# A change to a kernel

A Trainium2 kernel in raw Bass for eight cores. Each change is traced through the code before it is run; then its result is given, and at the end why.

## The inputs

From the reference program:

~~~python
D_MODEL = 1024
BATCH = 1
SEQ = 1024
DEPTH = 1
N_META = 16
D_RNN = 1280
LRU_BLOCKS = 10
LRU_BLOCK = D_RNN // LRU_BLOCKS
CONV_WIDTH = 4
LRU_C = 8.0
N_HEADS = 8
HEAD_DIM = 128
KV_RANK = 256
IDX_HEADS = 8
IDX_DIM = 64
TOPK_MAX = 256
Q_BLOCK = 128
D_FF = 4 * D_MODEL
DEEPNORM_ALPHA = (2.0 * DEPTH) ** 0.25
DEEPNORM_BETA = (8.0 * DEPTH) ** -0.25
LN_EPS = 1e-5
NEG_INF = -1e30
IN_SPLITS = (D_RNN, D_RNN, N_HEADS * HEAD_DIM, KV_RANK, IDX_HEADS * IDX_DIM, IDX_DIM, IDX_HEADS, D_MODEL, D_MODEL)
D_IN = sum(IN_SPLITS)
kernel_name = "hybrid_rglru_dsa_gated_deepnorm"
_drawn_inputs = setup_inputs
def setup_inputs(seed: int = 0) -> dict:
    key = jax.random.key(seed)
    ks = jax.random.split(key, 32)
    f32 = jnp.float32
    def nrm(k, shape, scale):
        return jax.random.normal(k, shape, f32) * scale
    u = jax.random.uniform(ks[10], (DEPTH, D_RNN), f32, 0.9, 0.999)
    a0 = u ** (1.0 / LRU_C)
    lam = jnp.log(a0) - jnp.log1p(-a0)
    return {
        "x": nrm(ks[0], (BATCH, SEQ, D_MODEL), 1.0),
        "meta_tokens": nrm(ks[1], (N_META, D_MODEL), 1.0),
        "ln_in_g": 1.0 + nrm(ks[2], (D_MODEL,), 0.02),
        "ln_in_b": nrm(ks[3], (D_MODEL,), 0.02),
        "w_in": nrm(ks[4], (DEPTH, D_MODEL, D_IN), D_MODEL ** -0.5),
        "conv_w": nrm(ks[5], (DEPTH, CONV_WIDTH, D_RNN), CONV_WIDTH ** -0.5),
        "conv_b": nrm(ks[6], (DEPTH, D_RNN), 0.02),
        "w_rg_a": nrm(ks[7], (DEPTH, LRU_BLOCKS, LRU_BLOCK, LRU_BLOCK), LRU_BLOCK ** -0.5),
        "b_rg_a": nrm(ks[8], (DEPTH, D_RNN), 0.02),
        "w_rg_x": nrm(ks[9], (DEPTH, LRU_BLOCKS, LRU_BLOCK, LRU_BLOCK), LRU_BLOCK ** -0.5),
        "b_rg_x": nrm(ks[11], (DEPTH, D_RNN), 0.02),
        "lru_lambda": lam,
        "kv_norm_g": 1.0 + nrm(ks[12], (DEPTH, KV_RANK), 0.02),
        "w_uk": nrm(ks[13], (DEPTH, N_HEADS, KV_RANK, HEAD_DIM), KV_RANK ** -0.5),
        "w_uv": nrm(ks[14], (DEPTH, N_HEADS, KV_RANK, HEAD_DIM), KV_RANK ** -0.5),
        "w_branch_a": nrm(ks[15], (DEPTH, D_RNN, D_MODEL), D_RNN ** -0.5),
        "w_branch_b": nrm(ks[16], (DEPTH, N_HEADS * HEAD_DIM, D_MODEL), (N_HEADS * HEAD_DIM) ** -0.5),
        "w_out": nrm(ks[17], (DEPTH, D_MODEL, D_MODEL), D_MODEL ** -0.5 * DEEPNORM_BETA),
        "ln1_g": 1.0 + nrm(ks[18], (DEPTH, D_MODEL), 0.02),
        "ln1_b": nrm(ks[19], (DEPTH, D_MODEL), 0.02),
        "w_up": nrm(ks[20], (DEPTH, D_MODEL, D_FF), D_MODEL ** -0.5),
        "b_up": nrm(ks[21], (DEPTH, D_FF), 0.02),
        "w_down": nrm(ks[22], (DEPTH, D_FF, D_MODEL), D_FF ** -0.5 * DEEPNORM_BETA),
        "b_down": nrm(ks[23], (DEPTH, D_MODEL), 0.02),
        "ln2_g": 1.0 + nrm(ks[24], (DEPTH, D_MODEL), 0.02),
        "ln2_b": nrm(ks[25], (DEPTH, D_MODEL), 0.02),
    }
def setup_inputs(seed=0):
    import zlib
    import numpy as np
    out = dict(_drawn_inputs(seed))
    spreads = {}
    factors = {'meta_tokens': 3.285,
     'conv_b': 2.818,
     'b_rg_a': 200.0,
     'b_rg_x': 64.0,
     'kv_norm_g': 8.0,
     'ln1_g': 2.785,
     'ln1_b': 2.688,
     'b_up': 4.592,
     'b_down': 19.037,
     'ln2_g': 23.186,
     'ln2_b': 22.849,
     'w_rg_a': 3.266}
    for name, (base, spread) in spreads.items():
        noise = np.random.default_rng([zlib.crc32(name.encode()), seed]).standard_normal(out[name].shape)
        drawn = base * np.exp(spread * noise) if base else spread * noise
        out[name] = __import__('jax').numpy.asarray(drawn.astype(out[name].dtype))
    for name, factor in factors.items():
        out[name] = (out[name] * factor).astype(out[name].dtype)
    return out
~~~

## The kernel

This version passes the check below. Parts that the changes do not touch are left out, as marked.

~~~python
from contextlib import ExitStack
import concourse.bass as bass
from concourse import mybir
F32 = mybir.dt.float32
F32R = mybir.dt.float32r
I32 = mybir.dt.int32
BF16 = mybir.dt.bfloat16
ALU = mybir.AluOpType
ACT = mybir.ActivationFunctionType
CORES = 8
P = 128
D = 1024
KC = D // P
S = 1024
META = 16
T = S + META
NT = S // P
OWN = P // CORES
D_RNN = 1280
NB = D_RNN // P
# ... lines 21 to 23 left out
IDX_HEADS = 8
IDX_DIM = 64
N_KV = RANK + IDX_DIM + IDX_HEADS
TOPK = 256
D_FF = 4096
HALF = 512
# ... lines 30 to 36 left out
THIRD = 348
TP = 3 * THIRD
PAD = 3
PASSES = ((0, 0), (0, 1), (1, 0))
N_IN = NT + 2
ROWS = [P, META] + [P] * NT
# ... lines 43 to 47 left out
UNIT = 2048
GATE_AT = KC * P
UNITS = [("qidx", i, UNIT) for i in range(2)] + [("kv", i, KC // 2 * N_KV) for i in range(2)]
# ... lines 51 to 53 left out
FIRST_TAIL = len(UNITS)
# ... lines 55 to 58 left out
UNIT_OF = {(name, i): u for u, (name, i, _) in enumerate(UNITS)}
E_SLOTS, H_SLOTS, X_SLOTS = 3, 6, 3
H_FIRST = E_SLOTS
X_FIRST = H_FIRST + H_SLOTS
KV_FIRST = X_FIRST + X_SLOTS
G_FIRST = KV_FIRST + 2
SLOTS = G_FIRST + 2
EARLY_UNITS = [u for u, (name, _, _) in enumerate(UNITS) if name in ("qidx", "q", "g")]
TAIL_SLOTS = [0, 1] + [H_FIRST + s for s in range(H_SLOTS)] + [E_SLOTS - 1]
def slot_of(u):
    name, i, _ = UNITS[u]
    if u in EARLY_UNITS:
        return EARLY_UNITS.index(u) % E_SLOTS
    if name == "kv":
        return KV_FIRST + i
    if name == "lru":
        return X_FIRST + i % X_SLOTS if i < NB else G_FIRST + i - NB
    return TAIL_SLOTS[(u - FIRST_TAIL) % len(TAIL_SLOTS)]
SLOT = [slot_of(u) for u in range(NU)]
LRU_SPLIT = KC * P
HIGH_ROWS = 3
IS_SPLIT = [name == "kv" or (name == "lru" and i < NB) for name, i, _ in UNITS[:FIRST_TAIL]]
POOL_LOW = [(name, i) in (("kv", 0), ("lru", 0)) for name, i, _ in UNITS[:FIRST_TAIL]]
ACC_UNITS = {"q0": ("q", 0, 2), "q1": ("q", 2, 2), "g0": ("g", 0, 2), "g1": ("g", 2, 2), "g2": ("g", 4, 1),
             "ga0": ("ga", 0, 2), "ga1": ("ga", 2, 2), "gb0": ("gb", 0, 2), "gb1": ("gb", 2, 2),
# ... lines 84 to 86 left out
    return [("acc", name, i) for i in range(ACC_UNITS[name][2])]
def prob_rounds(k):
    chunks = list(range(1, k + 2)) + [0]
    return [chunks[c:c + 4] for c in range(0, len(chunks), 4)]
# ... lines 91 to 106 stand in the diff
    jobs += acc("wo") + [("turn", "x1", m) for m in range(2)]
    for t in range(8):
        jobs += acc(f"up{t}") + ([("turn", "ff", t - 1)] if t else [])
    return jobs + [("turn", "ff", 7)] + acc("dn")
JOBS = tail_jobs()
TAIL_SPLIT = [UNIT_OF[n, i] for n, i, _ in UNITS[FIRST_TAIL:] if n in ("ba", "bb", "wo", "up", "dn")]
ACC_JOBS = [n for n, j in enumerate(JOBS) if j[0] == "acc"]
# ... lines 114 to 140 left out
def refine_rsqrt(dve, var, sd, rs, tmp):
    dve.reciprocal(rs, sd)
    dve.drain()
    dve.scalar_tensor_tensor(out=tmp, in0=rs, scalar=rs, in1=var, op0=ALU.mult, op1=ALU.mult)
    dve.drain()
    dve.tensor_scalar(tmp, tmp, -0.5, 1.5, ALU.mult, ALU.add)
    dve.drain()
# ... lines 148 to 160 stand in the diff
        return es.enter_context(nc.sbuf_tensor(name, shape, dt))
    def sem(name):
        return nc.alloc_semaphore(name=name)
    ident = sb("ident", [P, P])
    unit_row = sb("unit_row", [P, NT, HEADS, OWN], BF16)
    par = sb("par", [P, len(PARAMS), NB])
    rate = sb("rate", [P, NB])
# ... lines 168 to 179 left out
    var, sd, scale, tmp = (sb(n, [P, N_IN + 2]) for n in ("var", "sd", "scale", "tmp"))
# ... lines 181 to 192 left out
        at = -(-nc.sbuf_base // 32) * 32
        sb(name, [P, columns])
        return at
    def at_columns(name, base, first, columns, dt=F32):
        return nc.alloc_sbuf_tensor_at(name, [P, columns], dt, offset=base + 4 * first)[:, :]
    B = PAD + TP + 1
    ht = region("ht_region", 2 * KC * TP)
    work = region("work_region", 9 * B)
    lru_at = region("lru_region", 4 * KC // 2 * N_KV + KC * P + 2 * P + KC * P)
    early_at = region("early_region", E_SLOTS * UNIT + 2 * B - UNIT)
# ... lines 203 to 207 left out
    x1, res = at_columns("x1", hTo_at, 0, D), at_columns("res", hTo_at, D, D)
# ... lines 209 to 211 left out
    KVW = KC // 2 * N_KV
    XW = KC * P + 2 * P
    x_first = [4 * KVW, 0, XW + KC * P]
# ... lines 215 to 227 left out
    hsel = at_columns("hsel", hsel_at, 0, NB * P).rearrange("p (b n) -> p b n", b=NB)
# ... lines 229 to 237 left out
    scores = at_columns("scores", select_at, 0, T)
    q_tok = at_columns("q_tok", select_at, 0, IDX_HEADS * P).rearrange("p (h n) -> p h n", h=IDX_HEADS)
    sq_out = at_columns("sq_out", select_at, T, RANK)
    junk = nc.alloc_sbuf_tensor_at("junk", [P, T], BF16, offset=select_at + 4 * T)[:, :]
    gain = at_columns("gain", hsel_at, 0, D)
# ... lines 243 to 251 stand in the diff
    at += UNIT
    qT = at_columns("qT", ht, at, D).rearrange("p (h n) -> p h n", h=HEADS)
    oT = [at_columns(f"oT{p}", base, first, D, F32R).rearrange("p (h n) -> p h n", h=HEADS)
          for p, (base, first) in enumerate(((ht, at), (work, 2 * D)))]
# ... lines 256 to 260 left out
    tanh_b = at_columns("tanh_b", q_at, 0, D)
    ln1_b = at_columns("ln1_b", q_at, 0, D)
    bias_raw = at_columns("bias_raw", q_at, D, HALF)
    bias_pair = at_columns("bias_pair", q_at, D + HALF, HALF, F32R)
# ... lines 265 to 271 stand in the diff
    hs = [at_columns(f"hs{p}", at, 0, NB * P, F32R).rearrange("p (b n) -> p b n", b=NB)
          for p, at in enumerate((select_at, hsel_at))]
    mixed = at_columns("mixed", work, 4 * D, D)
    ff = [at_columns(f"ff{n}", work, 8 * D + HALF * n, HALF) for n in range(2)]
    mixT = [at_columns(f"mixT{p}", work, D * p, D, F32R).rearrange("p (c n) -> p c n", c=KC) for p in range(2)]
# ... lines 277 to 279 left out
    ps = es.enter_context(nc.psum_tensor("ps", [P, 8, HALF], F32))
# ... lines 281 to 287 left out
    ps_x = ps[:, 0:3, 0:THIRD]
    ps_gate = ps[:, 3:6, 0:THIRD]
    def thirds(ap):
        return ap.rearrange("p (c n) -> p c n", c=3)
# ... lines 292 to 298 left out
    par_loaded, gain_loaded, shift_loaded, kv_g_loaded, pos_loaded, core_loaded = (sem(n) for n in (
# ... lines 300 to 304 left out
    lam_neg, lam_exp, lam_plus, lam_log, rate_ready = (sem(n) for n in (
# ... lines 306 to 312 left out
    cbias_ready, logits, relu_ready, summed = (sem(n) for n in ("cbias_ready", "logits", "relu_ready", "summed"))
    (x_done, x_evicted, conv_done, r_done, r_ready, i_done, i_ready, x_gated, decayed,
     folded, root_ready, driven, selected) = (sem(n) for n in (
         "x_done", "x_evicted", "conv_done", "r_done", "r_ready", "i_done", "i_ready", "x_gated", "decayed", "folded", "root_ready", "driven", "selected"))
    mask_ready = sem("mask_ready")
    tail_high, tail_lowered, x_low, hs_high, hs_low = (sem(n) for n in (
        "tail_high", "tail_lowered", "x_low", "hs_high", "hs_low"))
    conv_begun = sem("conv_begun")
# ... lines 321 to 328 left out
    mixed_ready, x1_ready, var1, sd1, stored = (sem(n) for n in (
# ... lines 330 to 333 left out
        return sum(name not in ("lru", "kv") for name, _, _ in UNITS[:u + 1])
    def wait_slot(eng, u):
        before = [v for v in range(u) if SLOT[v] == SLOT[u]]
        name, i, _ = UNITS[u]
        if name == "lru" and 1 <= i < X_SLOTS:
            eng.wait_ge(kv_done, CHUNKS)
        elif not before and H_FIRST <= SLOT[u] < X_FIRST:
            eng.wait_ge(x_done, NB)
        elif before and name == "lru":
            b = UNITS[before[-1]][1]
            eng.wait_ge(*((x_done, b + 1) if b < 2 else (i_done, b - 1)))
        elif before:
            eng.wait_ge(u_used, uses_of(before[-1]))
            if SLOT[u] == E_SLOTS - 1 and u >= FIRST_TAIL:
                eng.wait_ge(selected, NB)
    def wait_low(eng, u):
        count = sum(IS_SPLIT[v] and POOL_LOW[v] == POOL_LOW[u] for v in range(u + 1))
        eng.wait_ge(u_low_pool if POOL_LOW[u] else u_low_dve, count)
# ... lines 352 to 359 left out
    def wait_loaded(eng, u):
        eng.wait_ge(u_loaded[SLOT[u]], 16 * loads_of(u))
    def split_high(act, u):
        wait_loaded(act, u)
        act.activation(high(u), raw(u)[:, 0:split_columns(u)], ACT.Copy).then_inc(u_high, 1)
    def split_low(eng, u):
        eng.wait_ge(u_high, sum(IS_SPLIT[:u + 1]))
# ... lines 367 to 370 left out
    def unit_ahead(n):
        p = ACC_JOBS.index(n) + AHEAD
        if AHEAD + 2 <= p < len(ACC_JOBS):
            _, name, i = JOBS[ACC_JOBS[p]]
            family, first, _ = ACC_UNITS[name]
            if UNIT_OF[family, first + i] in TAIL_SPLIT:
                return UNIT_OF[family, first + i]
        return None
    def tail_split_high(act, u):
        m = TAIL_SPLIT.index(u)
        wait_loaded(act, u)
# ... lines 382 to 389 stand in the diff
        dve.tensor_tensor(tail_parts(u)[1], raw(u), f32(tail_parts(u)[0]), ALU.subtract).then_inc(tail_lowered, 1)
    def unit(name, i):
        u = UNIT_OF[name, i]
        return high(u), low(u)
    def wait_round(eng, m):
        if ROUNDS[m][0] == "g":
            eng.wait_ge(g_folded, sum(kind == "g" for kind, _ in ROUNDS[:m + 1]))
        elif ROUNDS[m][0] in SPLIT_KINDS:
            eng.wait_ge(x_low, sum(kind in SPLIT_KINDS for kind, _ in ROUNDS[:m + 1]))
        else:
            eng.wait_ge(t_evicted, sum(kind != "g" for kind, _ in ROUNDS[:m + 1]))
    def own_columns(ap):
        return ap.rearrange("p (k j) -> p k j", j=OWN)
    def round_parts(m, part=0):
        kind, n = ROUNDS[m]
# ... lines 405 to 438 left out
        return max(m for m, (kind, n) in enumerate(ROUNDS) if kind == "prob" and n[0] == k)
    def round_of_o(k):
        return ROUNDS.index(("o", k))
    def last_round(kind):
        return max(m for m, r in enumerate(ROUNDS) if r[0] == kind)
# ... lines 444 to 453 left out
    def _(sp):
        def load_unit(u):
            wait_slot(sp, u)
            sp.dma_start(raw(u), io["weights"][u, :, 0:UNITS[u][2]]).then_inc(u_loaded[SLOT[u]], 16)
# ... lines 458 to 471 left out
        sp.dma_start(par[:, :, :], io["lru_params"]).then_inc(par_loaded, 16)
# ... lines 473 to 476 left out
        late = {("dn", 4): ("ln2_g", ln2_g), ("dn", 8): ("ln2_b", ln2_b)}
        for u in range(FIRST_LRU, NU):
            if UNITS[u][:2] in late:
                const, dst = late[UNITS[u][:2]]
                sp.wait_ge(mixed_ready, 2)
                sp.dma_start(dst, io[const].partition_broadcast(P)).then_inc(late_loaded[const], 16)
            load_unit(u)
        sp.wait_ge(stored, 32)
    @block.gpsimd
    def _(pool):
        pool.dma_start(kv_g, io["kv_norm_g"].partition_broadcast(P)).then_inc(kv_g_loaded, 16)
        pool.dma_start(qpos[:, :], io["qpos"]).then_inc(pos_loaded, 16)
# ... lines 489 to 504 left out
    def _(act):
        def moments(n):
            rows, c = slice(0, ROWS[n]), slice(n, n + 1)
# ... lines 508 to 516 left out
        def input_high(n):
# ... lines 518 to 521 left out
            act.activation(dst, turned_input(n), ACT.Copy).then_inc(h_high, 1)
# ... lines 523 to 529 left out
        def kv_roots(j):
# ... lines 531 to 534 left out
            act.activation(kv_sd[0:n, j, 1:2], k_mv[0:n, j, 1:2], ACT.Sqrt, bias=eps[0:n, :]).then_inc(kv_sd_ready, 1)
        def key_high(j):
            at, n = key_chunk(j)
            act.wait_ge(k_turned, j + 3)
            act.activation(kT2[0][:, at:at + n], ps_key[:, 0:n], ACT.Copy).then_inc(k_high, 1)
        def query_high():
            act.wait_ge(u_used, uses_of(UNIT_OF["qidx", 1]))
            act.activation(r32(q_tok[:, :, 0:IDX_DIM]), ps_qidx.rearrange("p (h n) -> p h n", h=IDX_HEADS),
                           ACT.Copy).then_inc(qidx_high, 1)
        def query_stack(m):
            act.wait_ge(k_turned, m + 1)
            act.activation(qs[:, 4 * m:4 * m + 4, :], ps_key.rearrange("p (h n) -> p h n", n=P),
                           ACT.Copy).then_inc(qs_ready, 1)
        def early_evict(e):
            name = EARLY_ACCS[e]
            family, first, parts = ACC_UNITS[name]
            act.wait_ge(u_used, uses_of(UNIT_OF[family, first + parts - 1]))
            own, t = (q_own if family == "q" else g_own), int(name[-1])
            w = min(HALF, (D if family == "q" else D_RNN) - HALF * t)
            act.activation(own[:, HALF * t:HALF * t + w], ps_early[:, 0:w], ACT.Copy).then_inc(early_read, 1)
        act.dma_start(gain, io["ln_in_g"].partition_broadcast(P)).then_inc(gain_loaded, 16)
        act.dma_start(shift_in, io["ln_in_b"].partition_broadcast(P)).then_inc(shift_loaded, 16)
        act.wait_ge(eps_ready, 1)
        act.activation(warm[:, :], eps[:, :], ACT.Sqrt)
        for n in range(-LEAD, N_IN + 5):
# ... lines 560 to 569 left out
            if n in (1, 2):
# ... lines 571 to 573 left out
                act.activation(w_widx[:, KC // 2 * i:KC // 2 * i + KC // 2, :], raw(u).rearrange(
                    "p (c n) -> p c n", n=N_KV)[:, :, RANK + IDX_DIM:N_KV], ACT.Copy).then_inc(widx_raw, 1)
# ... lines 576 to 587 left out
        for h in range(IDX_HEADS):
# ... lines 589 to 591 left out
            if h >= 2:
                act.wait_ge(summed, h - 1)
            act.activation(relu[h % 2][:, 0:2 * THIRD].rearrange("p (c n) -> p c n", c=2), ps[:, 3:5, 0:THIRD], ACT.Relu)
            act.activation(relu[h % 2][:, 2 * THIRD:T], ps[:, 5, 0:T - 2 * THIRD], ACT.Relu).then_inc(relu_ready, 1)
        def tail_job(n):
# ... lines 597 to 600 left out
            if kind == "acc" and i == ACC_UNITS[name][2] - 1 and name in ACC_BY_ACT:
# ... lines 602 to 605 left out
                elif name[:2] == "up":
# ... lines 607 to 610 left out
                    dst, src, func = ff[t % 2], ff[t % 2], ACT.Square
                else:
                    dst, func, by = tanh_b[:, HALF * t:HALF * t + HALF], ACT.Tanh, 0.5
                    act.wait_ge(turned, last_round("q") + 1)
                act.activation(dst, src, func, scale=by).then_inc(acc_by_act, 1)
# ... lines 616 to 621 stand in the diff
                    if name == "prob" and i[0] >= 2 and i[1] == 0:
                        act.wait_ge(weighed, i[0] - 1)
                    for src, dst in round_parts(m):
                        last = act.activation(dst, src, ACT.Copy, scale=0.5 if name == "mixed" else 1.0)
                    last.then_inc(t_evicted, 1)
                elif i == 2:
                    act.wait_ge(g_folded, 3)
                    act.wait_ge(mask_ready, 1)
                    act.activation(hs[0], hsel, ACT.Copy).then_inc(hs_high, 1)
                if name == "mixed" and i == 1:
                    act.wait_ge(mixed_ready, 2)
                    act.wait_ge(late_loaded["mlp_bias"], 32)
                    act.activation(bias_pair[0:2 * BIAS_GAP, :], bias_raw[0:2 * BIAS_GAP, :], ACT.Copy).then_inc(bias_high, 1)
                    for const, dst in (("ln1_g", ln1_g), ("ln1_b", ln1_b)):
                        act.dma_start(dst, io[const].partition_broadcast(P)).then_inc(late_loaded[const], 16)
            elif kind == "score":
                k = name
                pieces, w = score_pieces(k)
# ... lines 640 to 645 stand in the diff
            elif kind == "weigh":
                k = name
                act.wait_ge(weighed, k + 1)
                act.wait_ge(inv_ready, k + 1)
# ... lines 650 to 655 stand in the diff
                act.wait_ge(var1, v)
# ... lines 657 to 714 stand in the diff
        dve.memset(zeros[:, :, :], 0.0)
        dve.drain()
        for p in range(2):
            last = dve.tensor_copy(hT[p][:, :, T:TP], zeros[:, :, :])
# ... lines 719 to 721 left out
        def normalise(n):
            rows, c = slice(0, ROWS[n]), slice(n, n + 1)
# ... lines 724 to 733 left out
            dve.scalar_tensor_tensor(out=out, in0=xin[n % X_RING][rows, :], scalar=scale[rows, c], in1=shift_in[rows, :],
                                     op0=ALU.mult, op1=ALU.add).then_inc(h_ready, 1)
# ... lines 736 to 771 left out
        for n in range(-LEAD, N_IN + 5):
# ... lines 773 to 782 left out
            if n == 0:
                dve.wait_ge(id_ready, 1)
                dve.tensor_copy(unit_row[:, :, :, :], own_columns(ident[:, :]).unsqueeze(2).broadcast_to(
                    [P, NT, HEADS, OWN])).then_inc(rows_ready, 1)
                dve.tensor_tensor(pick[:, :], ident[:, 0:BIAS_ROWS], ident[:, BIAS_GAP:BIAS_GAP + BIAS_ROWS],
                                  ALU.add).then_inc(pick_ready, 1)
            if n == 2:
# ... lines 790 to 792 left out
                dve.tensor_scalar(widx[:, :], ps_key[:, 0:IDX_HEADS], IDX_SCALE, None, ALU.mult).then_inc(widx_ready, 1)
# ... lines 794 to 797 left out
        for h in range(IDX_HEADS):
            dve.wait_ge(relu_ready, h + 1)
            dve.drain()
            dve.scalar_tensor_tensor(out=scores, in0=relu[h % 2], scalar=widx[:, h:h + 1],
                                     in1=cbias if h == 0 else scores, op0=ALU.mult, op1=ALU.add).then_inc(summed, 1)
            if h == IDX_HEADS - 3:
                split_low(dve, UNIT_OF["lru", 1])
        dve.memset(x_pad[:, 0:PAD], 0.0).then_inc(zeroed, 1)
# ... lines 806 to 821 left out
        def select_bit():
            bit = bits_left.pop()
            dve.tensor_scalar(junk, scores, f32(sel["cand"][:, 0:1]), 0.0, ALU.is_ge, ALU.add,
                              accum_out=sel["count"][:, :])
            dve.drain()
            dve.tensor_scalar(sel["less"][:, :], sel["count"][:, :], sel["rank"][:, 0:1], float(bit), ALU.is_lt, ALU.mult)
            dve.drain()
            dve.scalar_tensor_tensor(out=sel["cand"][:, :], in0=sel["cand"][:, :], scalar=bit >> 1, in1=sel["less"][:, :],
                                     op0=ALU.bitwise_xor, op1=ALU.bitwise_xor)
            dve.drain()
        above, equal = junk, scores
        def mask_above():
            dve.tensor_tensor(sel["thr"][:, :], f32(sel["cand"][:, :]), sel["sign"][:, :], ALU.mult)
            dve.tensor_scalar(scores, scores, sel["sign"][:, 0:1], None, ALU.mult)
            dve.drain()
            dve.tensor_scalar(above, scores, sel["thr"][:, 0:1], 0.0, ALU.is_gt, ALU.add, accum_out=sel["count"][:, :])
            dve.drain()
            dve.tensor_scalar(equal, scores, sel["thr"][:, 0:1], None, ALU.is_equal)
            dve.tensor_scalar(sel["left"][:, :], sel["count"][:, :], -1.0, float(TOPK), ALU.mult, ALU.add)
            dve.drain()
        def mask_ties():
            dve.tensor_tensor_scan(order, equal, equal, 0.0, ALU.add, ALU.max)
            dve.drain()
            dve.scalar_tensor_tensor(out=equal, in0=order, scalar=sel["left"][:, 0:1], in1=equal, op0=ALU.is_le,
                                     op1=ALU.mult)
            dve.drain()
        def mask_write():
            dve.tensor_tensor(order, above, equal, ALU.add)
            dve.drain()
            dve.tensor_scalar(order, order, -1.0, -NEG, ALU.add, ALU.mult)
            dve.drain()
            dve.tensor_tensor(maskb[:, 0:T], order, maskb[:, 0:T], ALU.min).then_inc(mask_ready, 1)
        def column(name, b):
            return par[:, PARAMS.index(name), b:b + 1]
        dve.wait_ge(core_loaded, 16)
        core = dve.value_load(core_id[0:1, 0:1], min_val=0, max_val=CORES - 1)
        def convolve(b):
            dve.wait_ge(conv_begun, b + 1)
# ... lines 860 to 881 stand in the diff
                dve.bn_stats(stats[:, v, e, :], rows[:, HALF * e:HALF * e + HALF])
            dve.drain()
            dve.bn_aggr(mv[:, N_IN + v, :], stats[:, v, :, :])
            dve.drain()
            dve.tensor_tensor(var[:, c], mv[:, N_IN + v, 1:2], eps[:, :], ALU.add).then_inc(var1, 1)
# ... lines 887 to 892 left out
            for e in range(2):
                half = slice(HALF * e, HALF * e + HALF)
                dve.scalar_tensor_tensor(out=out[:, half], in0=rows[:, half], scalar=scale[:, c], in1=shift_of[1][:, half],
                                         op0=ALU.mult, op1=ALU.add).then_inc(x1_ready, 1)
        def two_banks(ap):
            return ap.rearrange("p (b n) -> p b n", b=2)
        def tail_job(n):
# ... lines 900 to 903 left out
            if kind == "acc" and i == ACC_UNITS[name][2] - 1 and name in ACC_BY_DVE:
                dve.wait_ge(u_used, acc_end(name))
                banks = ps[:, ACC_BANKS[name][0]:ACC_BANKS[name][-1] + 1, :]
                if name == "ba":
                    dve.wait_ge(acc_by_act, ACC_BY_ACT.index("ga1") + 1)
                    dve.scalar_tensor_tensor(out=two_banks(y_a), in0=two_banks(tanh_a), scalar=1.0, in1=banks, op0=ALU.add,
                                             op1=ALU.mult).then_inc(acc_by_dve, 1)
                elif name == "bb":
                    dve.wait_ge(acc_by_act, ACC_BY_ACT.index("gb1") + 1)
                    for e in range(2):
                        half = slice(HALF * e, HALF * e + HALF)
# ... lines 915 to 919 left out
                        dve.tensor_tensor(mixed[:, half], mixed[:, half], y_a[:, half], ALU.add).then_inc(mixed_ready, 1)
                elif name == "wo":
                    dve.scalar_tensor_tensor(out=two_banks(res), in0=two_banks(h_own[:, :]), scalar=ALPHA, in1=banks,
                                             op0=ALU.mult, op1=ALU.add).then_inc(acc_by_dve, 1)
                    dve.drain()
                    finish_norm(0, res, ("ln1_g", ln1_g), ("ln1_b", ln1_b), x1)
                elif name == "dn":
                    dve.scalar_tensor_tensor(out=two_banks(res), in0=two_banks(x1), scalar=ALPHA, in1=banks,
                                             op0=ALU.mult, op1=ALU.add).then_inc(acc_by_dve, 1)
                    dve.drain()
                    finish_norm(1, res, ("ln2_g", ln2_g), ("ln2_b", ln2_b), x1)
            elif kind == "turn":
                if name == "g":
# ... lines 933 to 936 left out
                    dve.tensor_tensor(own, src, own, ALU.mult).then_inc(g_folded, 1)
                    if i == 2:
                        dve.wait_ge(hs_high, 1)
                        dve.tensor_tensor(hs[1], hsel, f32(hs[0]), ALU.subtract).then_inc(hs_low, 1)
                elif name in SPLIT_KINDS:
                    (src, hi), (_, lo) = round_parts(m, 0)[0], round_parts(m, 1)[0]
                    dve.wait_ge(t_evicted, sum(kind != "g" for kind, _ in ROUNDS[:m + 1]))
                    dve.scalar_tensor_tensor(out=lo, in0=src, scalar=0.5 if name == "mixed" else 1.0, in1=f32(hi),
                                             op0=ALU.mult, op1=ALU.subtract).then_inc(x_low, 1)
# ... lines 946 to 950 left out
                elif name == "c" and i == 0:
                    dve.tensor_copy(cT[:, :, T:TP], zeros[:, 0:RC, :]).then_inc(zeroed, 1)
            elif kind == "score":
# ... lines 954 to 956 left out
                dve.drain()
                dve.tensor_scalar(att_bias[:, k:k + 1], top[:, k:k + 1], -SCALE, None, ALU.mult).then_inc(biased, 1)
            elif kind == "weigh":
# ... lines 960 to 965 stand in the diff
            dve.tensor_scalar(lam_tmp[:, 5, :], lam, -1.0, None, ALU.mult)
            dve.drain()
            dve.tensor_tensor(lam_tmp[:, 0, :], lam_tmp[:, 5, :], lam, ALU.min).then_inc(lam_neg, 1)
            dve.wait_ge(lam_exp, 1)
            dve.tensor_scalar(lam_tmp[:, 2, :], lam_tmp[:, 1, :], 1.0, None, ALU.add).then_inc(lam_plus, 1)
# ... lines 971 to 982 left out
            dve.scalar_tensor_tensor(out=lam_tmp[:, 3, :], in0=lam_tmp[:, 5, :], scalar=0.0, in1=lam_tmp[:, 3, :],
                                     op0=ALU.max, op1=ALU.add)
            dve.drain()
# ... lines 986 to 1020 stand in the diff
            for n_pass, (a, b) in enumerate(PASSES):
                last = pe.matmul(out, stationary[a], moving[b], start=start and n_pass == 0, stop=stop and n_pass == 2)
            return last
        def turn_input(n):
            rows = ROWS[n]
# ... lines 1026 to 1048 left out
        def keys(j):
            at, n = key_chunk(j)
            pe.wait_ge(h_low, j + 1)
            if j == 0:
                wait_low(pe, UNIT_OF["kv", 0])
                wait_low(pe, UNIT_OF["kv", 1])
# ... lines 1055 to 1103 left out
        for n in range(N_IN + 4):
# ... lines 1105 to 1120 left out
            if n == N_IN + 2:
                pe.wait_ge(h_low, N_IN - 1)
                wait_low(pe, UNIT_OF["lru", 0])
                for c in range(EARLY_CHUNKS):
                    recurrent_input(0, c)
        def logits_of(h):
            if h == 0:
                pe.wait_ge(k_low, CHUNKS)
            else:
                pe.wait_ge(relu_ready, h)
            for p in range(2):
                for c in range(3):
                    w = min(THIRD, T - THIRD * c)
                    last = pe.matmul(ps[:, 3 + c, 0:w], qs[:, h, :], kT2[p][:, THIRD * c:THIRD * c + w],
                                     start=p == 0, stop=p == 1)
            last.then_inc(logits, 1)
        def gate(g, which):
# ... lines 1138 to 1144 stand in the diff
            for c in range(KC // 2 * half, KC // 2 * half + KC // 2):
                if b > 0 or c >= EARLY_CHUNKS:
                    last = recurrent_input(b, c)
                if b == 0:
                    logits_of(c)
            return last
# ... lines 1151 to 1186 left out
        def accumulate(name, i):
            family, first, parts = ACC_UNITS[name]
            u = UNIT_OF[family, first + i]
            if i == 0:
# ... lines 1191 to 1198 left out
                elif name in ("bb", "wo") or family == "up":
                    wait_round(pe, last_round({"bb": "expand", "wo": "mixed", "up": "x1"}[family]))
# ... lines 1201 to 1208 left out
        def turn(m, kind, n):
            if m < 2:
                pe.wait_ge(x_evicted, NB)
            elif m < EARLY_ROUNDS + 2:
                if m >= EARLY_ROUNDS:
                    pe.wait_ge(i_ready, NB)
# ... lines 1215 to 1220 left out
            if kind in ("q", "g"):
                if kind == "g":
                    pe.wait_ge(g_ready, 1)
                    pe.wait_ge(selected, min(4 * n + 4, NB))
# ... lines 1225 to 1227 left out
            elif kind == "c":
                for e, j in enumerate(c_chunks(n)):
                    rows = key_chunk(j)[1]
                    for r in range(RC):
                        last = flip(RC * e + r, ctok[0:rows, j, P * r:P * r + P], rows)
            elif kind == "absorb":
                if n == 0:
                    wait_round(pe, last_round("q"))
                    wait_loaded(pe, UNIT_OF["uk", 0])
# ... lines 1237 to 1254 left out
            elif kind == "expand":
                if n == 0:
                    wait_round(pe, last_round("o"))
                    wait_loaded(pe, UNIT_OF["uv", 0])
# ... lines 1259 to 1264 left out
            else:
# ... lines 1266 to 1268 left out
                else:
                    pe.wait_ge(mixed_ready if kind == "mixed" else x1_ready, n + 1)
                for e in range(4):
                    at = P * e if kind == "ff" else P * (4 * n + e)
                    last = flip(e, src[:, at:at + P])
            last.then_inc(turned, 1)
        def score(k):
# ... lines 1276 to 1282 stand in the diff
            else:
                pe.wait_ge(exped, k)
            pieces, w = score_pieces(k)
            for c in range(pieces):
# ... lines 1287 to 1301 left out
        def tail_job(n):
            kind, name, i = JOBS[n]
            if kind == "acc":
                accumulate(name, i)
            elif kind == "turn":
                turn(ROUND_OF[n], name, i)
            elif kind == "score":
# ... lines 1309 to 1338 stand in the diff
    import numpy as np
    v = {n: np.asarray(a) for n, a in inputs.items()}
    widths = (D_RNN, D_RNN, HEADS * P, RANK, IDX_HEADS * IDX_DIM, IDX_DIM, IDX_HEADS, D, D)
    start = [sum(widths[:n]) for n in range(len(widths) + 1)]
# ... lines 1343 to 1346 left out
    def rows(w):
# ... lines 1348 to 1356 left out
    half = IDX_HEADS * IDX_DIM // 2
# ... lines 1358 to 1382 left out
def kernel(**inputs):
# ... lines 1384 to 1390 left out
    for core in range(CORES):
# ... lines 1392 to 1395 left out
    io = {n: nc.dram_tensor(f"in_{n}", a.shape, mybir.dt.from_np(a.dtype), kind="ExternalInput").ap()
          for n, a in maps[0].items()}
    io["out"] = nc.dram_tensor("out_0", (P, D), F32, kind="ExternalOutput").ap()
# ... lines 1399 to 1402 left out
~~~

## The check

Each version is built for the chip and then run in the instruction-level simulator with its race detector on. The run must end, and the outputs must be finite and agree with the reference within bounds. A version can fail by a data race, a semaphore race, a deadlock, NaN or inf, wrong values, a read of memory that it has not written, or a refusal by the build. The simulator fills memory that was never written with NaN and refuses most reads of bytes that still belong to an earlier tile.

## Change 1, to the kernel above

~~~diff
--- before.py
+++ after.py
@@ -91,16 +91,22 @@
 def tail_jobs():
     ga0, ga1 = acc("ga0"), acc("ga1")
     jobs = [("turn", "q", m) for m in range(2)] + ga0[:1]
-    jobs += [("turn", "absorb", m) for m in range(4)] + ga0[1:]
-    jobs += [("turn", "c", m) for m in range(5)] + [("turn", "g", m) for m in range(2)] + ga1 + [("turn", "g", 2)]
+    jobs += ga0[1:] + [("turn", "absorb", m) for m in range(2)] + ga1[:1]
+    jobs += [("turn", "absorb", m) for m in range(2, 4)] + ga1[1:] + [("turn", "c", m) for m in range(5)]
     fill = acc("gb0") + acc("gb1") + acc("ba")
+    jobs += [fill.pop(0), ("late", "drive", NB - 2)]
     for s in range(NT + 3):
         jobs += [("score", s, 0)] if s < NT else []
+        jobs += [("late", "state", NB - 2)] if s == 0 else []
         jobs += [fill.pop(0)] if fill else []
         if 1 <= s <= NT:
             jobs += [("turn", "prob", (s - 1, n)) for n in range(len(prob_rounds(s - 1)))]
+        if s == 1:
+            jobs += [("late", "state", NB - 1)]
         if 2 <= s <= NT + 1:
             jobs += [("weigh", s - 2, 0)]
+        if s == 2:
+            jobs += [("turn", "g", m) for m in range(3)]
         if s >= 3:
             jobs += [("turn", "o", s - 3)]
     jobs += fill + [("turn", "expand", m) for m in range(2)] + acc("bb") + [("turn", "mixed", m) for m in range(2)]
@@ -148,13 +154,10 @@
     dve.tensor_tensor(rs, rs, tmp, ALU.mult)
     dve.drain()
 PARAMS = ("conv0", "conv1", "conv2", "conv3", "conv_b", "b_a", "b_x", "lam")
-STEPS = NB + 3
 EARLY_CHUNKS = 2
-EARLY_JOBS = {NB: range(0, 3), NB + 1: range(3, 8), NB + 2: range(8, 17)}
-EARLY_EVICTS = {NB: range(0, 2), NB + 1: range(3, 7), NB + 2: range(8, 13)}
-EARLY_ROUNDS = 14
+EARLY_ROUNDS = 11
 KEY_BITS = 31
-BITS = [(0, 0), (3, 0), (4, 0)] + [(3 - n % 2, 0) for n in range(NB - 3)] + [(0, 2), (0, 2), (0, 2)]
+BITS = [0, 3, 4] + [3 - n % 2 for n in range(NB - 4)] + [0]
 def build_program(nc, io):
     es = ExitStack()
     def sb(name, shape, dt=F32):
@@ -243,9 +246,12 @@
     kv_g = at_columns("kv_g", hsel_at, D, RANK)
     x_pad = at_columns("x_pad", work, 0, PAD + TP)
     conv = [at_columns(f"conv{n}", work, B * (1 + at), TP) for n, at in enumerate((1, 0, 2))]
-    r_gate, i_gate, hid = (at_columns(name, work, B * (4 + n), TP) for n, name in ((0, "r_gate"), (1, "i_gate"), (4, "hid")))
-    a_dec = [at_columns("a_dec0", work, B * 6, TP), at_columns("a_dec1", early_at, (E_SLOTS - 1) * UNIT, TP)]
-    th = [at_columns("th0", work, B * 7, TP), at_columns("th1", early_at, (E_SLOTS - 1) * UNIT + B, TP)]
+    conv_last = at_columns("conv_last", lru_at, x_first[2], TP)
+    r_gate, i_gate, hid = (at_columns(name, work, B * (6 + n), TP) for n, name in enumerate(("r_gate", "i_gate", "hid")))
+    a_dec = [at_columns("a_dec0", work, B * 5, TP), at_columns("a_dec1", early_at, (E_SLOTS - 1) * UNIT, TP)]
+    th = [at_columns("th0", work, B * 4, TP), at_columns("th1", early_at, (E_SLOTS - 1) * UNIT + B, TP)]
+    def conv_of(b):
+        return conv[b % 3] if b < NB - 1 else conv_last
     at = H_SLOTS * UNIT
     lat = at_columns("lat", ht, at, UNIT).rearrange("p (r k h j) -> p r k h j", r=RC, k=NT, h=HEADS)
     x1T = [at_columns(f"x1T{p}", ht, at + D * p, D, F32R).rearrange("p (c n) -> p c n", c=KC) for p in range(2)]
@@ -265,7 +271,7 @@
     cT = at_columns("cT", work, 0, RC * TP).rearrange("p (r t) -> p r t", r=RC)
     at = RC * TP
     prob = [at_columns(f"prob{n}", work, at + B * n, TP) for n in range(2)]
-    order = at_columns("order", work, at + B, T)
+    order = at_columns("order", lru_at, x_first[1], T)
     at += 2 * B
     pT = [at_columns(f"pT{n}", work, at + CHUNKS * P * n, CHUNKS * P).rearrange("p (j n) -> p j n", j=CHUNKS)
           for n in range(2)]
@@ -382,8 +388,9 @@
         if m >= HIGH_ROWS:
             act.wait_ge(u_used, uses_of(TAIL_SPLIT[m - HIGH_ROWS]))
         else:
-            act.wait_ge(x_done, NB)
-            act.wait_ge(i_done, NB - 2)
+            act.wait_ge(i_done, NB)
+            act.wait_ge(mask_ready, 1)
+            act.wait_ge(x_gated, NB)
         act.activation(tail_parts(u)[0], raw(u), ACT.Copy).then_inc(tail_high, 1)
     def tail_split_low(dve, u):
         dve.wait_ge(tail_high, TAIL_SPLIT.index(u) + 1)
@@ -616,6 +623,10 @@
             elif kind == "turn":
                 if name != "g":
                     act.wait_ge(turned, m + 1)
+                    if name == "prob" and i == (0, 0):
+                        act.wait_ge(selected, NB - 1)
+                    if name == "prob" and i == (1, 0):
+                        act.wait_ge(folded, NB)
                     if name == "c" and i == 0:
                         act.wait_ge(conv_done, NB)
                         act.wait_ge(x_gated, NB - 2)
@@ -640,6 +651,8 @@
                 act.wait_ge(biased, k + 1)
                 if k >= 2:
                     act.wait_ge(turned, last_prob(k - 2) + 1)
+                if k == 1:
+                    act.wait_ge(x_gated, NB - 1)
                 act.activation(prob[k % 2][:, 0:pieces * w].rearrange("p (c n) -> p c n", c=pieces), ps_score(k),
                                ACT.Exp, bias=att_bias[:, k:k + 1], scale=SCALE,
                                accum_out=total[:, k:k + 1]).then_inc(exped, 1)
@@ -650,6 +663,11 @@
                 if k >= 1:
                     act.wait_ge(turned, round_of_o(k - 1) + 1)
                 act.activation(o_row, ps_weigh, ACT.Copy, scale=inv[:, k:k + 1]).then_inc(o_ready, 1)
+            elif kind == "late" and name == "state":
+                if i == NB - 2:
+                    input_gate(NB - 1)
+                else:
+                    root(NB - 1)
             if kind == "acc" and i == ACC_UNITS[name][2] - 1 and name in ("wo", "dn"):
                 v = 1 if name == "wo" else 2
                 act.activation(warm[:, :], eps[:, :], ACT.Sqrt)
@@ -657,58 +675,67 @@
                 act.activation(sd[:, N_IN + v - 1:N_IN + v], var[:, N_IN + v - 1:N_IN + v], ACT.Sqrt).then_inc(sd1, 1)
         def column(name, b):
             return par[:, PARAMS.index(name), b:b + 1]
-        for b in range(STEPS):
-            gr, gi = b - 2, b - 3
-            if 1 <= b <= NB:
-                act.wait_ge(x_done, b)
-                if b >= 2:
-                    act.wait_ge(conv_done, b - 1)
-                else:
-                    act.wait_ge(summed, IDX_HEADS)
-                    act.wait_ge(par_loaded, 16)
-                act.activation(thirds(x_pad[:, PAD:PAD + TP]), ps_x, ACT.Copy).then_inc(x_evicted, 1)
-                if b >= 4:
-                    act.wait_ge(x_gated, b - 3)
-                act.drain()
-                act.activation(conv[(b - 1) % 3], x_pad[:, PAD:PAD + TP], ACT.Identity, bias=column("conv_b", b - 1),
-                               scale=column("conv3", b - 1)).then_inc(conv_begun, 1)
-            if gi >= 0:
-                act.wait_ge(i_done, gi + 1)
-                if gi >= 1:
-                    act.wait_ge(driven, gi)
-                act.activation(thirds(i_gate), ps_gate, ACT.Tanh, bias=column("b_x", gi), scale=0.5).then_inc(i_ready, 1)
-                act.wait_ge(folded, gi + 1)
-                act.activation(th[gi % 2], th[gi % 2], ACT.Sqrt, scale=-0.25).then_inc(root_ready, 1)
+        def input_copy(b):
+            act.wait_ge(x_done, b + 1)
+            if b >= 1:
+                act.wait_ge(conv_done, b)
+            else:
+                act.wait_ge(summed, IDX_HEADS)
+                act.wait_ge(par_loaded, 16)
+            act.activation(thirds(x_pad[:, PAD:PAD + TP]), ps_x, ACT.Copy).then_inc(x_evicted, 1)
+            if 3 <= b < NB - 1:
+                act.wait_ge(x_gated, b - 2)
+            act.drain()
+            act.activation(conv_of(b), x_pad[:, PAD:PAD + TP], ACT.Identity, bias=column("conv_b", b),
+                           scale=column("conv3", b)).then_inc(conv_begun, 1)
+        def input_gate(g):
+            act.wait_ge(i_done, g + 1)
+            if g >= 1:
+                act.wait_ge(driven, g)
+            act.activation(thirds(i_gate), ps_gate, ACT.Tanh, bias=column("b_x", g), scale=0.5).then_inc(i_ready, 1)
+        def root(g):
+            act.wait_ge(folded, g + 1)
+            act.activation(th[g % 2], th[g % 2], ACT.Sqrt, scale=-0.25).then_inc(root_ready, 1)
+        def decay(g):
+            act.wait_ge(r_done, g + 1)
+            if g == 0:
+                act.wait_ge(rate_ready, 1)
+            act.drain()
+            act.activation(thirds(r_gate), ps_gate, ACT.Tanh, bias=column("b_a", g), scale=0.5).then_inc(r_ready, 1)
+            act.drain()
+            if g >= 2:
+                act.wait_ge(selected, g - 1)
+            half = rate[:, g:g + 1]
+            act.activation(a_dec[g % 2], r_gate, ACT.Exp, scale=half, bias=half)
+            act.activation(th[g % 2], r_gate, ACT.Tanh, scale=half, bias=half)
+            act.drain()
+            act.activation(r_gate, a_dec[g % 2], ACT.Square).then_inc(decayed, 1)
+        for b in range(NB):
+            if b >= 1:
+                input_copy(b - 1)
+            if b >= 3:
+                input_gate(b - 3)
+                root(b - 3)
             if b + 2 < NB:
                 split_high(act, UNIT_OF["lru", b + 2])
-            if 0 <= gr < NB:
-                act.wait_ge(r_done, gr + 1)
-                if gr == 0:
-                    act.wait_ge(rate_ready, 1)
-                act.drain()
-                act.activation(thirds(r_gate), ps_gate, ACT.Tanh, bias=column("b_a", gr), scale=0.5).then_inc(r_ready, 1)
-                act.drain()
-                if gr >= 2:
-                    act.wait_ge(selected, gr - 1)
-                half = rate[:, gr:gr + 1]
-                act.activation(a_dec[gr % 2], r_gate, ACT.Exp, scale=half, bias=half)
-                act.activation(th[gr % 2], r_gate, ACT.Tanh, scale=half, bias=half)
-                act.drain()
-                act.activation(r_gate, a_dec[gr % 2], ACT.Square).then_inc(decayed, 1)
-            for n in EARLY_EVICTS.get(b, ()):
-                tail_job(n)
+            if b >= 2:
+                decay(b - 2)
             if b == 1:
                 act.wait_ge(lam_neg, 1)
                 act.activation(lam_tmp[:, 1, :], lam_tmp[:, 0, :], ACT.Exp).then_inc(lam_exp, 1)
                 act.wait_ge(lam_plus, 1)
                 act.activation(lam_tmp[:, 3, :], lam_tmp[:, 2, :], ACT.Ln).then_inc(lam_log, 1)
-        for n in range(len(JOBS)):
-            if not any(n in done for done in EARLY_EVICTS.values()):
-                tail_job(n)
-        for e in range(2):
-            half = slice(HALF * e, HALF * e + HALF)
-            act.wait_ge(x1_ready, 3 + e)
-            act.dma_start(io["out"][:, half], x1[:, half]).then_inc(stored, 16)
+        input_copy(NB - 1)
+        input_gate(NB - 3)
+        root(NB - 3)
+        decay(NB - 2)
+        input_gate(NB - 2)
+        tail_job(0)
+        tail_job(1)
+        root(NB - 2)
+        decay(NB - 1)
+        for n in range(2, len(JOBS)):
+            tail_job(n)
     @block.vector
     def _(dve):
         dve.memset(eps[:, :], EPS).then_inc(eps_ready, 1)
@@ -860,22 +887,27 @@
             for t in range(PAD):
                 if t:
                     dve.drain()
-                last = dve.scalar_tensor_tensor(out=conv[b % 3], in0=x_pad[:, t:t + TP], scalar=column(f"conv{t}", b),
-                                                in1=conv[b % 3], op0=ALU.mult, op1=ALU.add)
+                last = dve.scalar_tensor_tensor(out=conv_of(b), in0=x_pad[:, t:t + TP], scalar=column(f"conv{t}", b),
+                                                in1=conv_of(b), op0=ALU.mult, op1=ALU.add)
             last.then_inc(conv_done, 1)
-        def recur(g):
+        def drive(g):
             dve.wait_ge(i_ready, g + 1)
-            dve.scalar_tensor_tensor(out=i_gate, in0=i_gate, scalar=1.0, in1=conv[g % 3], op0=ALU.add,
+            dve.scalar_tensor_tensor(out=i_gate, in0=i_gate, scalar=1.0, in1=conv_of(g), op0=ALU.add,
                                      op1=ALU.mult).then_inc(x_gated, 1)
             dve.drain()
             dve.wait_ge(root_ready, g + 1)
             dve.tensor_tensor(th[g % 2], th[g % 2], i_gate, ALU.mult).then_inc(driven, 1)
             dve.drain()
+        def state(g):
             dve.tensor_tensor_scan(hid, a_dec[g % 2], th[g % 2], 0.0, ALU.mult, ALU.add)
             dve.drain()
-            state = hid[:, META:T].rearrange("p (k c j) -> p k c j", k=NT, c=CORES)
-            dve.tensor_copy(own_columns(hsel[:, g, :]), state[:, :, bass.ds(core, 1), :].rearrange(
+            rows = hid[:, META:T].rearrange("p (k c j) -> p k c j", k=NT, c=CORES)
+            dve.tensor_copy(own_columns(hsel[:, g, :]), rows[:, :, bass.ds(core, 1), :].rearrange(
                 "p k c j -> p k (c j)")).then_inc(selected, 1)
+        def fold(g):
+            dve.wait_ge(decayed, g + 1)
+            dve.scalar_tensor_tensor(out=th[g % 2], in0=r_gate, scalar=1.0, in1=th[g % 2], op0=ALU.add,
+                                     op1=ALU.mult).then_inc(folded, 1)
         def finish_norm(v, rows, gain_of, shift_of, out):
             c = slice(N_IN + v, N_IN + v + 1)
             for e in range(2):
@@ -960,6 +992,13 @@
                 k = name
                 dve.wait_ge(exped, k + 1)
                 dve.reciprocal(inv[:, k:k + 1], total[:, k:k + 1]).then_inc(inv_ready, 1)
+            elif kind == "late":
+                if name == "drive" or i == NB - 1:
+                    drive(i)
+                if name == "state":
+                    state(i)
+                    if i < NB - 1:
+                        fold(i + 1)
         def decay_rate():
             dve.wait_ge(par_loaded, 16)
             lam = par[:, PARAMS.index("lam"), :]
@@ -986,35 +1025,32 @@
             dve.tensor_scalar(rate[:, :], lam_tmp[:, 3, :], -4.0, None, ALU.mult)
             first, last = PARAMS.index("b_a"), PARAMS.index("b_x")
             dve.tensor_scalar(par[:, first:last + 1, :], par[:, first:last + 1, :], 0.5, None, ALU.mult).then_inc(rate_ready, 1)
-        for b in range(STEPS):
-            gr, gi = b - 2, b - 3
-            if 1 <= b <= NB:
+        for b in range(NB):
+            if b >= 1:
                 convolve(b - 1)
-            if 0 <= gi < NB - 1:
-                recur(gi)
+            if b >= 3:
+                drive(b - 3)
+                state(b - 3)
             if 1 <= b < NB - 1:
                 split_low(dve, UNIT_OF["lru", b + 1])
             if b == 1:
                 decay_rate()
                 select_setup()
-            for _ in range(BITS[b][0]):
+            for _ in range(BITS[b]):
                 select_bit()
-            if gi == NB - 1:
-                recur(gi)
-            if 0 <= gr < NB:
-                dve.wait_ge(decayed, gr + 1)
-                dve.scalar_tensor_tensor(out=th[gr % 2], in0=r_gate, scalar=1.0, in1=th[gr % 2], op0=ALU.add,
-                                         op1=ALU.mult).then_inc(folded, 1)
-            for _ in range(BITS[b][1]):
-                select_bit()
+            if b >= 2:
+                fold(b - 2)
+        convolve(NB - 1)
+        drive(NB - 3)
+        state(NB - 3)
+        fold(NB - 2)
+        for _ in range(KEY_BITS - sum(BITS)):
+            select_bit()
+        mask_above()
+        mask_ties()
+        mask_write()
         for n in range(len(JOBS)):
             tail_job(n)
-            if JOBS[n] == ("turn", "c", 0):
-                mask_above()
-            if JOBS[n] == ("turn", "c", 2):
-                mask_ties()
-            if JOBS[n] == ("turn", "c", 4):
-                mask_write()
     @block.tensor
     def _(pe):
         def product(out, stationary, moving, start, stop):
@@ -1138,7 +1174,7 @@
             at = (GATE_AT if g + 2 < NB else 0) + P * which
             w = raw(UNIT_OF["lru", g + 2])[:, at:at + P]
             for q in range(3):
-                last = pe.matmul(ps[:, 3 + q, 0:THIRD], w, conv[g % 3][:, THIRD * q:THIRD * q + THIRD],
+                last = pe.matmul(ps[:, 3 + q, 0:THIRD], w, conv_of(g)[:, THIRD * q:THIRD * q + THIRD],
                                  start=True, stop=True)
             return last
         def input_half(b, half):
@@ -1276,7 +1312,6 @@
             if k == 0:
                 wait_round(pe, last_round("absorb"))
                 wait_round(pe, last_round("c"))
-                wait_round(pe, last_round("g"))
                 pe.wait_ge(zeroed, 3)
                 pe.wait_ge(mask_ready, 1)
                 pe.wait_ge(rows_ready, 1)
@@ -1309,30 +1344,40 @@
                 score(name)
             elif kind == "weigh":
                 weigh(name)
-        for b in range(STEPS):
-            gr, gi = b - 2, b - 3
-            if gi >= 0:
-                pe.wait_ge(r_ready, gi + 1)
-                gate(gi, 1).then_inc(i_done, 1)
-            if b < NB:
-                wait_low(pe, UNIT_OF["lru", b])
-                if b >= 1:
-                    pe.wait_ge(x_evicted, b)
-                input_half(b, 0)
-            elif b < NB + 2:
-                wait_loaded(pe, UNIT_OF["lru", b])
-            if 0 <= gr < NB:
-                pe.wait_ge(conv_done, gr + 1)
-                if gr >= 1:
-                    pe.wait_ge(i_ready, gr)
-                else:
-                    pe.wait_ge(relu_ready, IDX_HEADS)
-                gate(gr, 0).then_inc(r_done, 1)
-            if b < NB:
-                input_half(b, 1).then_inc(x_done, 1)
-            for n in EARLY_JOBS.get(b, ()):
-                tail_job(n)
-        for n in range(EARLY_JOBS[STEPS - 1][-1] + 1, len(JOBS)):
+        def recurrence_gate(g):
+            if g + 2 >= NB:
+                wait_loaded(pe, UNIT_OF["lru", g + 2])
+            pe.wait_ge(conv_done, g + 1)
+            if g >= 1:
+                pe.wait_ge(i_ready, g)
+            else:
+                pe.wait_ge(relu_ready, IDX_HEADS)
+            gate(g, 0).then_inc(r_done, 1)
+        def input_gate(g):
+            pe.wait_ge(r_ready, g + 1)
+            gate(g, 1).then_inc(i_done, 1)
+        for b in range(NB):
+            if b >= 3:
+                input_gate(b - 3)
+            wait_low(pe, UNIT_OF["lru", b])
+            if b >= 1:
+                pe.wait_ge(x_evicted, b)
+            input_half(b, 0)
+            if b >= 2:
+                recurrence_gate(b - 2)
+            input_half(b, 1).then_inc(x_done, 1)
+        input_gate(NB - 3)
+        for n in range(0, 2):
+            tail_job(n)
+        recurrence_gate(NB - 2)
+        tail_job(2)
+        input_gate(NB - 2)
+        tail_job(3)
+        recurrence_gate(NB - 1)
+        for n in range(4, 6):
+            tail_job(n)
+        input_gate(NB - 1)
+        for n in range(6, len(JOBS)):
             tail_job(n)
     es.close()
 def layout(inputs):
~~~

### Trace

1. The hunks in order.
- `tail_jobs`: new order of turns and accumulations, with `late` jobs for blocks 8 and 9; the g turns move to s == 2.
- Constants: `STEPS` and the EARLY tables go, `EARLY_ROUNDS` 14 → 11, `BITS` becomes flat.
- Buffers: `conv_last` at X slot 2; `th0`, `a_dec0`, `r_gate`, `i_gate` move inside `work`.
- `order` moves to `x_first[1]`.
- `tail_split_high`: waits `i_done` NB, `mask_ready` 1, `x_gated` NB.
- ACT turns, scores and late jobs: new waits on `selected`, `folded`, `x_gated`.
- ACT main loop: split into functions, with a new epilogue.
- DVE: `recur` becomes `drive`, `state`, `fold`; the mask is computed before the tail jobs.
- PE: `conv_of`, the g wait dropped from score 0, a new epilogue.

2. Jobs by hand: 0,1 q; 2,3 ga0; 4,5 absorb 0,1; 6 ga1[0]; 7,8 absorb 2,3; 9 ga1[1]; 10-14 c; 15 gb0[0]; 16 drive 8; 17 score 0; 18 state 8; 19 gb0[1]; 20 score 1; 21 gb1[0]; 22 prob(0,0); 23 state 9; 24 score 2; 25 gb1[1]; 26 prob(1,0); 27 weigh 0; 28-30 g. The rounds before prob are 2+4+5 = 11, which equals `EARLY_ROUNDS`. Rounds 11 and 12 wait `i_ready` NB, raised in ACT job 18. That job precedes every ACT prob eviction.

3. Bits: 0+3+4+(3+2+3+2+3+2)+0 = 22 in 10 entries, one per b in range(10). `KEY_BITS - sum(BITS)` = 9 remain, so all 31 run before `mask_above`.

4. Does the epilogue close a cycle? PE: i-gate 7, jobs 0,1, r-gate 8, job 2, i-gate 8, job 3, r-gate 9, jobs 4,5, i-gate 9. ACT: copy 9, i 7, root 7, decay 8, i 8, jobs 0,1, root 8, decay 9.
- r-gate 8 needs `conv_done` 9 and `i_ready` 8: both come earlier. decay 8 needs `r_done` 9 and `selected` 7.
- i 8 needs `i_done` 9 and `driven` 8, from `drive(7)`. root 8 needs `folded` 9, from `fold(8)`, which needs only `decayed` 9.
- r-gate 9 needs `i_ready` 9, raised before ACT jobs 0,1. decay 9 needs `selected` 8, from `state(7)`.
- Jobs 4,5 need q evictions, and ACT makes those after i 8, which PE has fed. No cycle in the printed waits.

5. Late jobs. DVE job 16 `drive(8)`: `i_ready` 9 and `root_ready` 9 exist. ACT job 18 waits `i_done` 10 and `driven` 9; both are met. DVE job 18 runs `state(8)` and `fold(9)`, which waits `decayed` 10, raised before ACT job 2. ACT job 22 waits `selected` 9: met by DVE job 18. ACT job 23 waits `folded` 10: met. DVE job 23 needs `i_ready` 10 and `root_ready` 10 from ACT jobs 18 and 23. ACT does not wait for DVE job 23 there. Closed.

6. Buffer overlaps in `work`, B = 1048: x_pad 0, conv1 1048, conv0 2096, conv2 3144, th0 4192, a_dec0 5240, r_gate 6288, i_gate 7336, hid 8384. The region is 9B = 9432 columns, so hid ends inside it.
- cT is 0..2087, over x_pad and conv1 (last block 7). The waits `conv_done` NB and `x_gated` 8 cover both.
- prob0 is 2088..3131, over conv1's tail and conv0, whose last block is 6, since block 9 has `conv_last`. Covered by the same waits.
- prob1 is 3136..4179, over conv2 with block 8. `if k == 1: act.wait_ge(x_gated, NB - 1)` covers it, and i-gate 8 on PE precedes `drive(8)` through `i_ready`.
- pT0 is 4184..5335, over th0 and a_dec0. `selected` 9 follows the scan of block 8.
- pT1 is 5336..6487, over a_dec0 and r_gate. `act.wait_ge(folded, NB)` follows the last reader of r_gate.

7. `conv_last` is at XW+KC*P = 2304, 1044 columns within slot 2's 1280. Slot 2 held lru 2, 5, 8. Before `input_copy(9)` writes, ACT waited `x_done` 10, and `input_gate(6)` in trip b = 9 waited `i_done` 7, the last gate read of lru 8's weights. Units 10 and 11 use G slots, so no load follows into slot 2. The skipped wait `x_gated` for b = 9 is right, because conv0 is not reused. ACT writes `conv_last` first, then DVE waits `conv_begun` 10.

8. `order` is at column 0, 1040 columns, over X slot 1 with lru 7. Its last gate read is `i_done` 6; DVE passed `i_ready` 8 and `conv_begun` 10 (hence `x_done` 10) beforehand. It no longer shares bytes with prob1. The tail high rows wait for `mask_ready` and `x_gated` NB. Every DVE read of `order` follows a drain.

9. Same-engine hazards. The Trainium skill's VectorE page says that ordering by queue alone does not make a read-after-write safe. `drive` drains after each result, `state` drains between scan and copy, and `fold(9)` reads r_gate and th1 from ACT through `decayed`. `mask_above` ends with a drain before `mask_ties`. Closed.

10. Use order of weight units: now ga 0, 1, 2, then uk after absorb 3, then ga 3; before, uk came between ga 0 and ga 1. `uses_of` counts along `UNITS`, whose tail order is left out. If it is ga0, uk, ga1, ga2, ga3, the count for ga 1 is +3; if each accumulation adds 1, that is reached at ga 2 and so late but safe; ACT then waits at job 3 for PE job 6, which needs ACT only up to `decay(9)`, before job 2, in the printed lines. Any slot reuse by later units stands behind the ninth tail unit on SP, which waits `selected` NB.

11. Loads. Four ga, one uk and four gb make nine, if uk is one unit; the ninth, gb1[1], is in slot 2 and waits `selected` NB, raised in DVE job 23. PE first needs it in job 25. Closed for PE.

12. Can a split ahead meet that wait too early? ba 0 is ACC_JOBS index 8, and `tail_split_high` waits for its load and `x_gated` NB. With AHEAD 1 it is asked for at index 7, job 25, after job 23. With AHEAD 2 it would be at job 21, where ACT could never reach `root(9)`. `AHEAD`'s definition and the calls are left out; `HIGH_ROWS = 3` fits either value. This stays open and is the main risk.

13. PSUM. The removed g wait in score 0: g rounds are now rounds at or after 13, while score 0 still waits absorb and c, the rounds below 11. ACT reads gate banks 3-5 at job 18, after score 0 and gb0[0] were issued on PE. The banks of `ps_score` and `ACC_BANKS` are left out. PE's own guards put the gate-bank wait at round 11, so early rounds stay off those banks. The skill's PSUM page makes two engines on one bank and quadrant an error, but no printed line shows such a pair here.

14. g turns: `selected` reaches 10 in job 23, before jobs 28-30. ba follows at s = 3, after `hs_high` and `hs_low`, and `hs[0]` over scores waits `mask_ready`. DVE job 30 folds first and then waits `hs_high`, so ACT's `g_folded` 3 is met.

15. Weighing: the printed waits order every overlap and close every cycle. The riskiest new access is pT1 over r_gate, closed by `act.wait_ge(folded, NB)`. The remaining danger is a deadlock through the split of ba 0, which needs an unseen AHEAD above 1. The forecast is a pass, with deadlock the chief alternative.

Verdict before the run: it passes the check (chance of passing: 60 in 100).

### Result

The version deadlocked.

~~~text
DeadlockException: Deadlock detected!
simulate(): machine quiescent with 24 timeline(s) still parked — deadlock:
  Core 0: SP waits for DVE, DVE waits for ACT, ACT waits for SP.
  Core 0: SP is stuck at I-238 (DMACopy, kernel.py:464): selected (Sem181) is 9 and must be >= 10. DVE I-1968 (TensorCopy, kernel.py:905) would add 1, but comes 7 instructions after I-1959, where DVE is stuck.
  Core 0: DVE is stuck at I-1959 (TensorTensor, kernel.py:397): tail_high (Sem183) is 0 and must be >= 1. ACT I-870 (Activation, kernel.py:394) would add 1, but comes 2 instructions after I-868, where ACT is stuck; 44 more instructions would add to it.
  Core 0: ACT is stuck at I-868 (EventSemaphore, just before kernel.py:394): u_loaded0 (Sem116) is 80 an
~~~

## Trying a fix

Step 12's danger is real: `selected` 9 below 10 parks SP, and `tail_high` 0 and cut-off `u_loaded0` 80 place DVE and ACT in ba 0's split, likely job 21. Its `x_gated` NB wait closes a second cycle. Repair: block 9's `drive` and `state` must precede gb1's first job.

~~~diff
--- before.py
+++ after.py
@@ -98,10 +98,8 @@
     for s in range(NT + 3):
         jobs += [("score", s, 0)] if s < NT else []
-        jobs += [("late", "state", NB - 2)] if s == 0 else []
+        jobs += [("late", "state", NB - 2 + s)] if s < 2 else []
         jobs += [fill.pop(0)] if fill else []
         if 1 <= s <= NT:
             jobs += [("turn", "prob", (s - 1, n)) for n in range(len(prob_rounds(s - 1)))]
-        if s == 1:
-            jobs += [("late", "state", NB - 1)]
         if 2 <= s <= NT + 1:
             jobs += [("weigh", s - 2, 0)]
~~~

State 9 becomes job 21 and gb1[0] job 22. `root(9)` needs `folded` 10 and `drive(9)` needs `i_ready` 10, both supplied by job 18, so `selected` and `x_gated` reach 10 before any engine enters the split. SP then loads gb1[1] and ba 0. Buffer orders only grow stronger. The remaining risk is a second fault in PSUM banks or later slot reuse that the deadlock hid; the printed guards make that less likely than a pass. Chance of passing: 72 in 100.

The patched version deadlocked.

~~~text
DeadlockException: Deadlock detected!
simulate(): machine quiescent with 5 timeline(s) still parked — deadlock:
  Core 0: SP is stuck at I-4593 (UnconditionalBranch, just after kernel.py:462): stored (Sem216) is 0 and must be >= 32. Nothing found on this core adds to it.
  Core 0: PL is stuck at I-4607 (EventSemaphore, just after kernel.py:507): barrier_Pool_Activation_PE_DVE_SP_gather (Sem96) is 3 and must be >= 4. SP I-4604 (Drain, just after kernel.py:462) would add 1, but comes 1 instruction after I-4593, where SP is stuck.
  Core 0: ACT is stuck at I-4599 (EventSemaphore, just after kernel.py:673): barrier_Pool_Activation_PE_DVE_SP_release (Sem97) is 0 and must be >= 1. PL I-4608 (EventSemaphore) would add 4, but comes 1 instruction after I-4607, where PL is stuck.
[cut]
~~~

### A second try, on top of the first

The first fault is gone: no engine is parked in a tail job any more, and only the end of the program is. A second fault now shows. SP's last line, `sp.wait_ge(stored, 32)`, finds `stored` 0, and the message says that nothing on this core adds to it. PL at 3 of 4 and ACT at the release barrier merely wait for SP; the message is cut after ACT. The change deleted, with ACT's old job loop, the closing loop over two halves: the wait `x1_ready` 3 + e and the DMA to `io["out"]` that adds 16 each. Its new epilogue ends at `tail_job(n)`. The repair must supply both stores, 2 × 16 = 32, after ACT's last job. Dropping SP's wait would leave the output unwritten.

~~~diff
--- before.py
+++ after.py
@@ -735,4 +735,8 @@
         for n in range(2, len(JOBS)):
             tail_job(n)
+        for e in range(2):
+            half = slice(HALF * e, HALF * e + HALF)
+            act.wait_ge(x1_ready, 3 + e)
+            act.dma_start(io["out"][:, half], x1[:, half]).then_inc(stored, 16)
     @block.vector
     def _(dve):
~~~

The first `finish_norm` raises `x1_ready` to 2 and the second to 3 and 4, so each store follows the DVE write of its half, and `stored` reaches 32. All engines ran through their jobs in the last run, so no earlier deadlock remains. The patch brings no new buffer or count. What stays open is the values, which no run has compared yet, and a race reported only at the end. Chance of passing: 87 in 100.

The patched version passed the check.

The run confirms that both faults are gone and the compared values agree; the patched version was not run on a chip. The first patch leaves PE's order as it was, since PE does nothing in a `late` job. It moves block 9's `root` on ACT, and its `drive` and `state` on DVE, ahead of these engines' parts of gb1's first job, where the split of `ba` 0 is made, and of the turn of prob (0, 0). Job 21 as the place of the split rested on the left-out AHEAD, and so does this patch: with AHEAD 3 the split would stand in job 19, still before block 9's `state`. The first try's "before any engine enters the split" is false: after `root(9)` ACT may enter it at once, and it waits there for the load and for `x_gated` while DVE finishes. That wait can be met, because DVE's `drive(9)` and `state(9)` now stand before DVE's own part of the split. "must precede gb1's first job" is too strong: delaying that split would also serve.

## Why change 1 failed

The rule that decides the first fault comes from the code: each engine takes its waits in order, so a wait cannot be met by work that stands behind it on the same queue, even through other engines. The first unit split ahead needed such work twice, through SP's load order and through `x_gated` NB. Before the change, `recur` of block 9 preceded every DVE tail job, so both counts were already full or could fill.

The second fault follows the rule for a wait for at least a count: some remaining instruction has to supply that count. Before the change, ACT's two output stores did so for SP's final wait. The first deadlock hid their loss, because SP was parked at an earlier load and never reached that wait. A chip would hang too (not run).

The trace in hindsight. Step 12 found the cycle, placed it at job 21 for AHEAD 2, then left it open, and step 15 still forecast a pass with "the printed waits order every overlap and close every cycle". That sentence went further than step 12 allowed. Step 15 also named the split of `ba` 0 as the remaining danger, which was false on printed lines alone: a final wait had lost its increments.

Step 1 said only "split into functions, with a new epilogue" and missed that the hunk deletes the two output stores, so a hang was certain whatever AHEAD is. Tracing each removed increment to its wait would have shown it. The first try made the same omission: its forecast looked for a hidden fault in PSUM banks or slot reuse. The patched version has the stores again.

Step 12 also considered the `x_gated` NB wait without setting it against DVE's own `tail_split_low`: with the split in job 21, that wait alone closes a cycle, whatever the slot. AHEAD is left out, so that cycle could be stated only conditionally.

To carry over. When a loop is rewritten into functions and its last steps are postponed among later jobs, match every removed increment to its remaining waits. Then check that no load or split issued ahead needs, directly or through other engines, a count raised by a postponed step that itself stands behind a wait for that load or split.
